# A change to a kernel

A Trainium2 kernel in raw Bass. Each change is traced through the code before it is run; then its result is given, and at the end why.

## The inputs

From the reference program:

~~~python
D_MODEL = 1024
BATCH = 1
SEQ = 512
DEPTH = 1
CTX_LEN = 256
GRID_W = 64
CHUNK = 64
EPS = 1e-6
GLA_HEADS = 4
GLA_DK = 64
GLA_DV = 128
GLA_INNER = GLA_HEADS * GLA_DV
GLA_RANK = 16
GLA_GATE_NORM = 16.0
SSD_HEADS = 8
SSD_P = 64
SSD_N = 64
SSD_GROUPS = 2
SSD_INNER = SSD_HEADS * SSD_P
SSD_CONV_DIM = SSD_INNER + 2 * SSD_GROUPS * SSD_N
CONV_K = 3
D_MIX = GLA_INNER + SSD_INNER
D_FF = -(-8 * D_MODEL // (3 * 256)) * 256
PROJ_SIZES = (GLA_HEADS * GLA_DK, GLA_HEADS * GLA_DK, GLA_INNER, GLA_INNER, 2 * GLA_RANK,
              SSD_INNER, SSD_CONV_DIM, 2 * SSD_HEADS)
D_IN_PROJ = sum(PROJ_SIZES)
PROJ_SPLITS = tuple(int(s) for s in np.cumsum(PROJ_SIZES)[:-1])
DEPTH_2 = 2
N_BRANCH = 4
BRANCH_WIDTH = 256
HEAD_DIM = 64
N_HEADS = BRANCH_WIDTH // HEAD_DIM
MLA_Q_RANK = 256
MLA_KV_RANK = 128
MLA_NOPE_DIM = 64
MLA_ROPE_DIM = 32
MLA_V_DIM = BRANCH_WIDTH // N_HEADS
ROPE_BASE = 10000.0
CONV_CH = BRANCH_WIDTH
CONV_WIDTH = 31
FORGET_BIAS_INIT = 3.0
TOP_K = 2
def setup_inputs(seed=0):
    out = dict(first_inputs(seed))
    for name, value in second_inputs(seed + 1).items():
        if name != "x":
            out[name + "_2"] = value
    return out
def setup_inputs(seed=0):
    import zlib
    import numpy as np
    out = dict(_drawn_inputs(seed))
    spreads = {}
    factors = {'conv_b': 4.02,
     'gla_bg_f': 2.769,
     'gla_bg_b': 2.969,
     'b_gate_2': 8.0,
     'b_forget_2': 56.232,
     'mla_q_norm_2': 8.0,
     'mla_kv_norm_2': 8.0,
     'conv_b_2': 6.546,
     'conv_ln_g_2': 7.291,
     'conv_ln_b_2': 8.0,
     'b_router_group_2': 4.623,
     'b_router_expert_2': 6.121}
    for name, (base, spread) in spreads.items():
        noise = np.random.default_rng([zlib.crc32(name.encode()), seed]).standard_normal(out[name].shape)
        drawn = base * np.exp(spread * noise) if base else spread * noise
        out[name] = jnp.asarray(drawn.astype(out[name].dtype))
    for name, factor in factors.items():
        out[name] = (out[name] * factor).astype(out[name].dtype)
    return out
~~~

## The kernel

This version passes the check below. Parts that the changes do not touch are left out, as marked.

~~~python
from contextlib import ExitStack, contextmanager
import concourse.bass as bass
from concourse import mybir
F32 = mybir.dt.float32
I32 = mybir.dt.int32
U32 = mybir.dt.uint32
ALU = mybir.AluOpType
ACT = mybir.ActivationFunctionType
AX = mybir.AxisListType
P = 128
D = 1024
KD = D // P
LAT, CTX = 512, 256
LT, CT = LAT // P, CTX // P
NT = LT + CT
HB = 512
# ... lines 17 to 23 left out
FT = FF // P
ROWS, GW = LAT // 64, 64
CONV_T = 6
C_Q, C_V, C_R, C_LR, C_Z, C_X, C_DT = 0, 512, 1024, 1536, 1568, 2080, 2848
LAYERS = 2
EPS_B = 1e-5
ALPHA = (2.0 * LAYERS) ** 0.25
H2 = 4
MD = 96
RD = 16
ARENA = 25000
# ... lines 35 to 46 stand in the diff
            return ctx.enter_context(nc.sbuf_tensor(name, shape, dt))
# ... lines 48 to 54 stand in the diff
                spare = [s for n, s in block_sems.items() if n not in taken] if table is layer_sems else []
                if spare:
                    n = next(n for n in block_sems if n not in taken)
                    taken.add(n)
                    table[name] = block_sems[n]
                else:
                    table[name] = ctx.enter_context(nc.semaphore(name if table is not layer_sems else "layer_" + name))
            return table[name]
        taken = set()
        @contextmanager
        def in_layer(engine):
# ... lines 66 to 69 left out
        ps = ctx.enter_context(nc.psum_tensor("banks", [P, 8, HB], F32))
        x_res = sb("x_res", [P, LT, D])
        hT = sb("hT", [P, KD, LAT + CTX])
        ring = sb("ring", [P, SLOTS, KD, HB])
        arena = sb("arena", [P, ARENA])
        ident = sb("ident", [P, P])
        u_le = sb("u_le", [P, P])
        u_ge = sb("u_ge", [P, P])
        u_lt = sb("u_lt", [P, P])
        n_ge = sb("n_ge", [P, P])
        ones = sb("ones", [P, P])
        nones = sb("nones", [P, P])
        causal = sb("causal", [P, P])
        eps_a = sb("eps_a", [P, 1])
        eps_b = sb("eps_b", [P, 1])
        one_c = sb("one_c", [P, 1])
        half_pi = sb("half_pi", [P, 1])
        cols = sb("cols", [P, 96 + 22 + 54])
# ... lines 88 to 103 left out
        def rendezvous(eng, name):
            passed[name] = passed.get(name, 0) + 1
            eng.drain().then_inc(S("stage_done"), 1)
            eng.wait_ge(S("stage_done"), 4 * passed[name])
        def mm(out, pairs):
            pairs = list(pairs)
            for i, (l, r) in enumerate(pairs):
                last = nc.tensor.matmul(out, l, r, start=(i == 0), stop=(i == len(pairs) - 1))
            return last
# ... lines 113 to 120 left out
        def slot(n):
            return ring[:, n % SLOTS, :, :]
        def load(sp, n, it, halves):
            sp.wait_ge(S("chunk_free"), n + 1 + SLOTS * it)
            for dst, src in halves:
                sp.dma_start(dst, src).then_inc(S(f"chunk_in{n % SLOTS}"), 16)
        def landed(pe, n, it):
            pe.wait_ge(S(f"chunk_in{n % SLOTS}"), 32 * (n // SLOTS + 1) + 32 * it)
# ... lines 129 to 133 left out
        def A(at, *shape):
            return cut(at, *shape)[0]
# ... lines 136 to 220 left out
        def mod_act(act):
            act.dma_start(mod_tmp[0:8, :], t["c"][0].rearrange("(k p) -> k p", p=P)).then_inc(S("cond_in"), 16)
            act.dma_start(mod_tmp[8:16, :], t["c_ctx"].rearrange("(k p) -> k p", p=P)).then_inc(S("cond_in"), 16)
            act.dma_start(mod_bias[0:2, :], t["b_mod"].broadcast_to([2, 6 * D])).then_inc(S("small_in"), 16)
# ... lines 225 to 233 left out
            nc.scalar.activation(c_silu, ps[:, 5, 0:16].rearrange("p (r k) -> p k r", r=2), ACT.Silu).then_inc(S("cond_silu"), 1)
            act.wait_ge(S("mod_free"), SLOTS + 12)
            act.dma_start(mod_tmp[0:96, :], mod_row[0:2, :].rearrange("r (k p) -> r k p", p=P)).then_inc(S("mod_turned"), 16)
        def mod_pe(pe):
            pe.sem_inc(S("chunk_free"), SLOTS)
            pe.wait_ge(S("cond_in"), 32)
            nc.tensor.transpose(ps[:, 5, 0:16], mod_tmp[0:16, :], ident[0:16, 0:16]).then_inc(S("cond_acc"), 1)
            pe.wait_ge(S("cond_silu"), 1)
            pe.sem_inc(S("mod_acc"), 1)
            for it, u in rounds(pe, 12, SLOTS):
                landed(pe, N_MOD + u, it)
                pe.wait_ge(S("mod_free"), it * SLOTS + u + 1)
                mm(ps[0:2, u, :], [(c_silu[:, k, :], slot(N_MOD + u)[:, k, :]) for k in range(KD)]).then_inc(S("mod_acc"), 1)
                pe.drain().then_inc(S("chunk_free"), 1)
# ... lines 248 to 251 left out
            nc.tensor.transpose(ps[:, 4, 96:192], mod_tmp[0:96, :], ident[0:96, 0:96]).then_inc(S("cols_acc"), 1)
# ... lines 253 to 257 left out
        def mod_dve(dve):
            V = nc.vector
            dve.wait_ge(S("small_in"), 7 * 16)
            dve.sem_inc(S("mod_free"), SLOTS)
            for it, u in rounds(dve, 12, SLOTS):
                dve.wait_ge(S("mod_acc"), it * SLOTS + u + 2)
                at = bass.ds(it * (SLOTS * HB) + u * HB, HB)
                V.tensor_tensor(mod_row[0:2, at], ps[0:2, u, :], mod_bias[0:2, at], ALU.add).then_inc(S("mod_free"), 1)
# ... lines 266 to 274 left out
            for r, chunk, g in ((0, 1, 0), (1, 1, 0), (0, 4, 8)):
                at = 48 * r + 8 * chunk
# ... lines 277 to 280 left out
        def rms_act(act, name, rows, junk):
# ... lines 282 to 285 left out
            nc.scalar.activation(stat[:, 8:8 + n], stat[:, 0:n], ACT.Sqrt, bias=eps_a[:, :], scale=1.0 / D).then_inc(S(name + "_rms"), 1)
        def rms_dve(dve, name, rows, dst):
# ... lines 288 to 292 left out
            for i, row in enumerate(rows):
                V.tensor_scalar(dst[:, i, :], row, stat[:, 16 + i:17 + i], None, ALU.mult).then_inc(S(name + "_hat"), 1)
        def turn_pe(pe, name, src, tiles, need, bank0=0, nk=KD):
# ... lines 296 to 337 left out
        def proj_pe(pe):
# ... lines 339 to 343 left out
            for c, i, c0, w in row_jobs:
                if c != chunk:
                    if chunk >= 0:
                        pe.drain().then_inc(S("chunk_free"), 1)
                    landed(pe, N_IN + c, 0)
                    chunk = c
                mm(ps[:, bank(), 0:w], [(hT[:, k, tok_of(i)], slot(N_IN + c)[:, k, c0:c0 + w]) for k in range(KD)]).then_inc(S("proj_acc"), 1)
                g += 1
            for c, k0, w in col_jobs:
                if c != chunk:
                    pe.drain().then_inc(S("chunk_free"), 1)
# ... lines 355 to 431 left out
        def proj_dve(dve):
# ... lines 433 to 458 left out
            for k in range(CONV_T):
                lat = xbc[:, k, 0:LAT].rearrange("p (a b) -> p a b", b=GW)
                ctxl = xbc[:, k, LAT:LAT + CTX]
                for n, (dy, dx) in enumerate(pairs):
                    wcol = convw_c[:, 6 * (3 * dy + dx) + k:6 * (3 * dy + dx) + k + 1]
                    src = img[:, k, dy:dy + ROWS, dx:dx + GW]
# ... lines 465 to 469 left out
                for dx in range(3):
                    wcol = convw_c[:, 6 * (3 + dx) + k:6 * (3 + dx) + k + 1]
                    src = line[:, k, dx:dx + CTX]
# ... lines 473 to 596 left out
        def ssd_pe(pe):
            m = 0
            for n, (d, i) in enumerate(SCAN):
# ... lines 600 to 606 left out
                mm(ps[:, 2, 8:16], [(ones[:, :], a)]).then_inc(S("ssd_cum"), 1)
                pe.wait_ge(S("ssd_xw"), n + 1)
                mm(ps[:, 5, :], [(xb_tok[:, i, 512:640], s_xw)]).then_inc(S("ssd_bx"), 1)
# ... lines 610 to 735 left out
        def out_pe(pe):
            turn_pe(pe, "o_turn", o_mix, LT, "merged")
            pe.wait_ge(S("o_turn_free"), KD)
            for j in range(2):
# ... lines 740 to 746 left out
                pe.drain().then_inc(S("chunk_free"), 1)
# ... lines 748 to 766 left out
        def up_sp(sp):
            for it, u in rounds(sp, UP, SLOTS):
                n = N_GU + u if not isinstance(it, int) else N_GU + it * SLOTS + u
                r = it if not isinstance(it, int) else 0
                at = bass.ds(it * (SLOTS * 256) + u * 256, 256)
                load(sp, n, r, [(slot(n)[:, :, 256 * h:256 * (h + 1)], t[w][0][:, at].rearrange("(k p) n -> p k n", p=P))
                                for h, w in enumerate(("w_gate", "w_up"))])
        def up_pe(pe):
            pe.wait_ge(S("ffn_turn_free"), KD)
            for it, u in rounds(pe, UP, SLOTS):
# ... lines 777 to 779 left out
                for f in range(2):
                    b = 4 * (u % 2) + 2 * f
                    pe.wait_ge(S("ffn_free"), it * (2 * SLOTS) + 2 * u + f + 1)
                    mm(ps[:, b, :], [(slot(n)[:, k, P * f:P * (f + 1)], hT[:, k, 0:LAT]) for k in range(KD)])
                    mm(ps[:, b + 1, :], [(slot(n)[:, k, 256 + P * f:256 + P * (f + 1)], hT[:, k, 0:LAT]) for k in range(KD)]).then_inc(S("ffn_acc"), 1)
                pe.drain().then_inc(S("chunk_free"), 1)
        def up_act(act):
            for it, u in rounds(act, UP, SLOTS):
                for f in range(2):
# ... lines 789 to 791 left out
                    nc.scalar.activation(ffn_sil[:, f, :], ps[:, 4 * (u % 2) + 2 * f, :], ACT.Silu).then_inc(S("ffn_silu"), 1)
        def up_dve(dve):
            dve.sem_inc(S("ffn_free"), 4)
            for it, u in rounds(dve, UP, SLOTS):
                for f in range(2):
                    g = it * (2 * SLOTS) + 2 * u + f
                    dve.wait_ge(S("ffn_silu"), g + 1)
                    dst = hid[:, bass.ds(g, 1), :].rearrange("p a b -> p (a b)") if not isinstance(it, int) else hid[:, g, :]
                    nc.vector.tensor_tensor(dst, ffn_sil[:, f, :], ps[:, 4 * (u % 2) + 2 * f + 1, :], ALU.mult).then_inc(S("ffn_free"), 1)
        def down_rows(n):
            return ring[:, n % SLOTS, 0:4, :].rearrange("p (f h) n -> p f (h n)", f=2)
# ... lines 803 to 806 left out
        def down_pe(pe):
            for j in range(UP):
# ... lines 809 to 815 left out
                pe.drain().then_inc(S("chunk_free"), 1)
# ... lines 817 to 856 left out
        w_br = A(6144, 4, 2, D)
        merged = A(14336, KD, LAT)
        gate_s = A(18432, 2, LAT)
        gate_t = A(19456, 2, LAT)
        w_rt = A(6144, KD, 36)
# ... lines 862 to 865 left out
        gix = A(6676, LT * 8).bitcast(U32).rearrange("p (a b) -> p a b", a=LT)
        emx = A(6708, LT, 8)
        eix = A(6740, LT * 8).bitcast(U32).rearrange("p (a b) -> p a b", a=LT)
# ... lines 869 to 876 left out
        oh = A(6988, 2, LT, NE)
        ohs = A(7244, LT, NE)
        rank = A(7372, LT, NE)
        cnt = A(7500, NE)
        over_n = A(7532, NE)
        over_end = A(7564, NE)
        over_at = A(7596, NE)
        rt_t = A(7628, 2 * LT, NE)
        r_ = A(7884, 2 * LT)
        o_ = A(7892, 2 * LT)
        q_ = A(7900, 2 * LT)
        b_ = A(7908, 2 * LT)
# ... lines 889 to 909 stand in the diff
        ang = A(272, 3, LT, RD)
        f_bias = sb("f_bias", [P, H2])
        f_log = sb("f_log", [P, LT, H2])
        f_tmp = sb("f_tmp", [P, LT, H2])
# ... lines 914 to 922 stand in the diff
        def rope_pool(pool):
            g = nc.gpsimd
# ... lines 925 to 934 stand in the diff
            nc.scalar.activation(ang[:, 1, :, :], ang[:, 0, :, :], ACT.Abs)
            act.drain()
            nc.scalar.activation(rope[:, 0, :, :], ang[:, 1, :, :], ACT.Sin, scale=-1.0, bias=half_pi[:, :])
        def rope_pe(pe):
            pe.wait_ge(S("pos_float"), 1)
            nc.tensor.transpose(ps[:, 0, 0:LT], pos_f[:, :], ident[0:LT, 0:LT]).then_inc(S("pos_acc"), 1)
        def rope_dve(dve):
            V = nc.vector
            dve.wait_ge(S("pos_in"), 16)
            V.tensor_copy(pos_f[:, :], pos_i[:, :]).then_inc(S("pos_float"), 1)
            dve.wait_ge(S("pos_acc"), 1)
# ... lines 946 to 961 left out
        def at_layer(name, lay):
            return t[name][bass.ds(lay, 1)]
        def layer_consts_act(act, lay):
            rows = [(0, "mla_q_norm_2", 2), (2, "mla_kv_norm_2", 1), (3, "b_gate_2", 32), (97, "conv_b_2", 2),
# ... lines 966 to 981 left out
        def mla_pe(pe, R):
            pe.wait_ge(S("rows_in"), 7 * 16)
            nc.tensor.transpose(ps[:, 7, 0:103], rows_tmp[0:103, :], ident[0:103, 0:103]).then_inc(S("c2_acc"), 1)
            pe.sem_inc(S("x_ready"), LT)
            turn_pe(pe, "x_turn", x_res, LT, "x_ready")
            pe.wait_ge(S("x_turn_free"), KD)
            landed(pe, N_Z0, R)
            for i in range(LT):
                mm(ps[:, 2 + i, 0:420], [(hT[:, k, tok_of(i)], slot(N_Z0)[:, k, 0:420]) for k in range(KD)]).then_inc(S("z0_acc"), 1)
            pe.drain().then_inc(S("chunk_free"), 1)
# ... lines 992 to 994 left out
            for i in range(LT):
                mm(ps[:, 2 + i, 0:384], [(cq_t[:, k, tok_of(i)], slot(N_UQ)[:, k, 0:384]) for k in range(2)]).then_inc(S("uq_acc"), 1)
            for i in range(LT):
                pe.wait_ge(S("uq_free"), i + 1)
                mm(ps[:, 2 + i, :], [(ckv_t[:, tok_of(i)], slot(N_UQ)[:, 2, :])]).then_inc(S("uq_acc"), 1)
            pe.drain().then_inc(S("chunk_free"), 1)
            pe.wait_ge(S("roped"), 1)
            for g in range(2 * H2):
                src = (q_raw, k_raw)[g % 2]
# ... lines 1004 to 1009 left out
        def mla_act(act):
# ... lines 1011 to 1029 left out
            def scaled(k, t0, w, src):
                dst = cq_t[:, k, :] if k < 2 else ckv_t
# ... lines 1032 to 1034 left out
            for i in range(LT):
                act.wait_ge(S("uq_acc"), i + 1)
                A_(q_raw[:, i, :, :], ps[:, 2 + i, 0:384].rearrange("p (h d) -> p h d", h=H2), ACT.Copy).then_inc(S("uq_free"), 1)
# ... lines 1038 to 1044 left out
            for g in range(2 * H2):
                act.wait_ge(S("mqk_acc"), g + 1)
                A_((mq_t, mk_t)[g % 2][0:MD, g // 2, :], ps[0:MD, 6 + g % 2, :], ACT.Copy).then_inc(S("mqk_free"), 1)
# ... lines 1048 to 1102 left out
        def soft_pe(pe, nm, q, k, v, p, pt, row=None):
            def scores(u):
# ... lines 1105 to 1112 left out
                nc.tensor.matmul(ps[:, u % 2, w - P:w], ident[:, :], causal[:, :], start=False, stop=True).then_inc(S(nm + "_acc"), 1)
# ... lines 1114 to 1133 left out
        def soft_act(act, nm, p, pt, scale, branch):
            def turned(u):
# ... lines 1136 to 1139 left out
                nc.scalar.activation(pt[h % 2][:, 0:i + 1, tok_of(i)], ps[:, 2 + u % 2, 0:(i + 1) * P].rearrange("p (a b) -> p a b", b=P),
                                     ACT.Copy).then_inc(S(nm + "_ptc"), 1)
# ... lines 1142 to 1168 left out
        def pj_pe(pe, R):
# ... lines 1170 to 1174 left out
            for n, tiles in ((N_SB, (0, 1, 2, 3)), (N_VV, None), (N_CV, (2, 3, 0, 1)), (N_FX, (0, 1, 2, 3))):
                landed(pe, n, R)
                for j in tiles or range(LT):
# ... lines 1178 to 1182 left out
                    mm(ps[:, bank(), :], pairs).then_inc(S("pj_acc"), 1)
                    g += 1
                pe.drain().then_inc(S("chunk_free"), 1)
# ... lines 1186 to 1250 left out
        def conv_pe(pe):
            pe.wait_ge(S("cv_full"), 1)
            mm(ps[:, 0, :], [(ones[:, :], c_acc[:, k, :]) for k in range(2)]).then_inc(S("cv_mean"), 1)
            pe.wait_ge(S("cv_sq"), 1)
            mm(ps[:, 1, :], [(ones[:, :], c_sq[:, k, :]) for k in range(2)]).then_inc(S("cv_var"), 1)
# ... lines 1256 to 1360 left out
        def gate_pe(pe, R):
            pe.wait_ge(S("wbr_in"), 4 * 16)
            for j in range(8):
                br, half = divmod(j, 2)
                landed(pe, N_GT + j, R)
                for d in range(4):
# ... lines 1367 to 1371 left out
                    mm(ps[:, 4 + g % 4, :], [(w_br[:, br, k, c0:c0 + P], yT[:, br, k, :]) for k in range(2)]).then_inc(S("gt_acc"), 1)
                pe.drain().then_inc(S("chunk_free"), 1)
            pe.wait_ge(S("gt_free"), 32)
            for j in range(2):
                landed(pe, N_WO + j, R)
                for i in range(LT):
                    mm(ps[:, 2 * i + j, :], [(merged[:, k, tok_of(i)], slot(N_WO + j)[:, k, :]) for k in range(KD)]).then_inc(S("wo_acc"), 1)
                pe.drain().then_inc(S("chunk_free"), 1)
# ... lines 1380 to 1390 left out
        def gate_dve(dve):
            V = nc.vector
            for g in range(32):
                j, d = divmod(g, 4)
                dst = merged[:, 4 * (j % 2) + d, :]
# ... lines 1396 to 1409 left out
        def ln_load(act, lay, which):
            act.dma_start(ln_row[:, 0, :], at_layer(which + "_g_2", lay).broadcast_to([P, D])).then_inc(S(which + "_in"), 16)
            act.dma_start(ln_row[:, 1, :], at_layer(which + "_b_2", lay).broadcast_to([P, D])).then_inc(S(which + "_in"), 16)
# ... lines 1413 to 1434 left out
        def route_act(act, lay):
# ... lines 1436 to 1440 left out
            act.dma_start(x_rows.rearrange("(t p) d -> p t d", p=P), x_res[:, :, :]).then_inc(S("rows_out"), 16)
# ... lines 1442 to 1447 left out
        def route_pe(pe):
            pe.sem_inc(S("m_ready"), LT)
            turn_pe(pe, "m_turn", x_res, LT, "m_ready")
            pe.wait_ge(S("m_turn_free"), KD)
# ... lines 1452 to 1458 left out
            mm(ps[:, 3, 128:160], [(ones[:, :], ohs[:, j, :]) for j in range(LT)]).then_inc(S("rank_acc"), 1)
        def route_dve(dve):
            V = nc.vector
            dr = dve.drain
# ... lines 1463 to 1480 left out
            dr()
            V.tensor_tensor(gohm, iota[:, None, 0:4].to_broadcast([P, LT, 4]), gidx[:, :, None].to_broadcast([P, LT, 4]), ALU.is_equal)
            dr()
            V.tensor_tensor(gsel, lg[:, :, 4:36].rearrange("p t (g e) -> p t g e", g=GROUPS),
                            gohm[:, :, :, None].to_broadcast([P, LT, GROUPS, PER_GROUP]), ALU.mult)
            dr()
            V.tensor_reduce(ing, gsel.rearrange("p t g e -> p t e g"), AX.X, ALU.add)
            dr()
            for i in range(LT):
                V.max(emx[:, i, :], ing[:, i, :])
            dr()
# ... lines 1492 to 1498 left out
            dr()
            V.reciprocal(e_w[:, 0, :], e_w[:, 0, :])
            for j in range(2):
                V.scalar_tensor_tensor(eid[:, j, :], gidx, float(PER_GROUP), eid[:, j, :], ALU.mult, ALU.add)
            dr()
            V.tensor_tensor(e_w[:, 0, :], e_w[:, 0, :], grp_p, ALU.mult)
            for j in range(2):
                V.tensor_tensor(oh[:, j, :, :], iota[:, None, :].to_broadcast([P, LT, NE]), eid[:, j, :][:, :, None].to_broadcast([P, LT, NE]), ALU.is_equal)
            dr()
            V.tensor_tensor(e_w[:, 1, :], e_w[:, 1, :], e_w[:, 0, :], ALU.mult)
            V.tensor_tensor(ohs, oh[:, 0, :, :], oh[:, 1, :, :], ALU.add)
            dr().then_inc(S("chosen"), 1)
            dve.wait_ge(S("rank_acc"), 1)
# ... lines 1512 to 1521 stand in the diff
            V.tensor_tensor(over_at, over_end, over_n, ALU.subtract)
            V.tensor_tensor(ove_t, over_end[:, None, :].to_broadcast([P, OVER, NE]), iota[:, 0:OVER][:, :, None].to_broadcast([P, OVER, NE]), ALU.is_le)
            dr()
            V.tensor_reduce(ove_f, ove_t, AX.X, ALU.add)
# ... lines 1526 to 1532 stand in the diff
            dr()
            V.tensor_reduce(r_, rt_t, AX.X, ALU.add)
            dr()
# ... lines 1536 to 1552 stand in the diff
            V.tensor_tensor(o_, o_, b_, ALU.mult)
            dr()
# ... lines 1555 to 1568 stand in the diff
            for j in range(2 * LT):
                g.indirect_dma_start(out=slot_tok, out_offset=bass.IndirectOffsetOnAxis(ap=tab_i[:, j:j + 1], axis=0),
# ... lines 1571 to 1728 stand in the diff
            def body(b, c, n, it):
# ... lines 1730 to 1756 stand in the diff
                                         in_offset=bass.IndirectOffsetOnAxis(ap=row_i[:, j * LT + i:j * LT + i + 1].bitcast(U32), axis=0)).then_inc(S("comb_in"), 16)
        def combine_dve(dve, lay):
            V = nc.vector
            dve.wait_ge(S("comb_in"), 2 * LT * 16 * lay + 2 * LT * 16)
            V.tensor_scalar(x_res[:, :, :], x_res[:, :, :], ALPHA, None, ALU.mult)
            dve.drain()
            for j in range(2):
                for i in range(LT):
                    V.scalar_tensor_tensor(x_res[:, i, :], comb[:, i, j, :], e_w[:, j, i:i + 1], x_res[:, i, :], ALU.mult, ALU.add)
                dve.drain()
        def set_back(eng, name, n, clear=()):
            eng.drain().then_inc(S("all_done"), 1)
            eng.wait_ge(S("all_done"), n * 4 + 4)
            if name == "pool":
                eng.sem_inc(S("clearing"), 1)
                for s in clear:
                    eng.sem_clear(s)
                eng.drain().then_inc(S("set_back"), 1)
            eng.wait_ge(S("set_back"), n + 1)
        @block.sync
        def _(sp):
# ... lines 1778 to 1782 left out
            with in_layer("sp"), sp.Fori(0, LAYERS, 1) as lay:
# ... lines 1784 to 1989 left out
~~~

## The check

Each version is built for the chip and then run in the instruction-level simulator with its race detector on. The run must end, and the outputs must be finite and agree with the reference within bounds. A version can fail by a data race, a semaphore race, a deadlock, NaN or inf, wrong values, a read of memory that it has not written, or a refusal by the build. The simulator fills memory that was never written with NaN and refuses most reads of bytes that still belong to an earlier tile.

## Change 1, to the kernel above

~~~diff
--- before.py
+++ after.py
@@ -35,12 +35,13 @@
 CW = 31
 NE, EF = 32, 256
 GROUPS, PER_GROUP = 4, 8
-XBLK = 40
-OVER = XBLK - NE
+CAP = 80
+OVER = (2 * LAT - 1) // CAP
+XBLK = NE + OVER
 NEG = -1.0e30
 SLOTS = 4
 A_CHUNKS = 12 + 6 + 2 + 11 + 11
-B_CHUNKS = 5 + 1 + 8 + 2 + 2 * XBLK
+B_CHUNKS = 5 + 1 + 8 + 2 + 2 * NE
 def build(nc, t):
     with ExitStack() as ctx:
         def sb(name, shape, dt=F32):
@@ -48,7 +49,7 @@
         ring_sems, block_sems, layer_sems = {}, {}, {}
         inside = {"now": False}
         RING = {"chunk_free", "all_done", "set_back", "clearing", "out_done",
-                "tab_zero", "tab_put", "tab_in", "xg_in0", "xg_in1", "comb_in"} | {f"chunk_in{n}" for n in range(SLOTS)}
+                "tab_zero", "tab_put", "tab_in", "ov_in", "y_fill", "xg_in0", "xg_in1", "comb_in"} | {f"chunk_in{n}" for n in range(SLOTS)}
         def S(name):
             table = ring_sems if name in RING else layer_sems if inside["now"] else block_sems
             if name not in table:
@@ -889,21 +890,23 @@
         tab_i = A(7916, 2 * LT).bitcast(I32)
         row_i = A(7924, 2 * LT).bitcast(I32)
         ove_f = A(7932, OVER)
-        ove_i = A(7940, OVER).bitcast(I32)
-        ove_t = A(7948, OVER, NE)
-        tok_tab = A(8204, XBLK).bitcast(I32)
-        tok_cur = [A(8244, 1).bitcast(I32), A(8245, 1).bitcast(I32)]
-        xg = A(8246, 2, D)
-        xg_t = A(10294, 2, KD, P)
-        e_sil = A(12342, 2, EF)
-        e_h = A(12854, 2, EF)
-        e_ht = A(13366, 2, 2, P)
-        yb = A(13878, 2, D)
-        comb = A(15926, LT, 2, D)
+        ove_i = A(7944, OVER).bitcast(I32)
+        go_f = A(7956, 2)
+        go_i = A(7958, 2).bitcast(I32)
+        ove_t = A(7960, OVER, NE)
+        tok_tab = A(8344, XBLK).bitcast(I32)[0:CAP, :]
+        tok_cur = [A(8388, 1).bitcast(I32)[0:CAP, :], A(8389, 1).bitcast(I32)[0:CAP, :]]
+        xg = A(8392, 2, D)[0:CAP]
+        xg_t = A(10440, 2, KD, CAP)
+        e_sil = A(11720, 2, 2, CAP)
+        e_ht = A(12040, 2, 2, CAP)
+        yb = A(12360, 2, D)[0:CAP]
+        comb = A(14408, LT, 2, D)
         rope = sb("rope", [P, 2, LT, RD])
         iota = sb("iota", [P, NE])
         tok_id = sb("tok_id", [P, LT], I32)
-        zero_i = sb("zero_i", [P, XBLK], I32)
+        zero_i = sb("zero_i", [CAP, XBLK], I32)
+        seen_over = sb("seen_over", [P, 1])
         pos_i = A(0, P)[0:LT, :].bitcast(I32)
         pos_f = A(128, P)[0:LT, :]
         freq = A(256, RD)
@@ -914,9 +917,9 @@
         bn = A(24200, LT, 2, 6)
         mv = A(24300, LT, 2)
         c2 = cols[:, 0:103]
-        slot_tok = nc.dram_tensor("slot_token", [P * XBLK, 1], I32, kind="Internal").ap()
+        slot_tok = nc.dram_tensor("slot_token", [CAP * XBLK, 1], I32, kind="Internal").ap()
         x_rows = nc.dram_tensor("x_rows", [LAT, D], F32, kind="Internal").ap()
-        y_rows = nc.dram_tensor("y_rows", [XBLK * P, D], F32, kind="Internal").ap()
+        y_rows = nc.dram_tensor("y_rows", [XBLK * CAP, D], F32, kind="Internal").ap()
         N_B = A_CHUNKS
         LAYER_ROUNDS = B_CHUNKS // SLOTS
         N_Z0, N_UQ, N_SB, N_VV, N_CV, N_FX, N_GT, N_WO, N_EX = (N_B + j for j in (0, 1, 2, 3, 4, 5, 6, 14, 16))
@@ -925,10 +928,14 @@
             g.iota(iota[:, :], pattern=[[1, NE]], base=0, channel_multiplier=0, allow_small_or_imprecise_dtypes=True)
             g.iota(tok_id[:, :], pattern=[[P, LT]], base=0, channel_multiplier=1)
             g.memset(zero_i[:, :], 0)
+            g.memset(seen_over[:, :], 0.0)
             for j in range(RD):
                 last = g.memset(freq[:, j:j + 1], float(10000.0 ** (-j / RD)))
             pool.drain().then_inc(S("freq_full"), 1)
         def rope_act(act):
+            for at in range(0, OVER * CAP, LAT):
+                n = min(LAT, OVER * CAP - at)
+                act.dma_start(y_rows[NE * CAP + at:NE * CAP + at + n, :], t["x"][0][0:n, :]).then_inc(S("y_fill"), 16)
             act.dma_start(pos_i[:, :], t["positions_2"][0].rearrange("(t p) -> t p", p=P)).then_inc(S("pos_in"), 16)
             act.wait_ge(S("ang_red"), 1)
             nc.scalar.activation(rope[:, 1, :, :], ang[:, 0, :, :], ACT.Sin)
@@ -1512,10 +1519,10 @@
             V.tensor_copy(rank, ps[:, 3, 0:128].rearrange("p (t n) -> p t n", t=LT))
             V.tensor_copy(cnt, ps[:, 3, 128:160])
             dr()
-            V.tensor_scalar(over_n, cnt, 128.5, None, ALU.is_gt)
-            dr()
-            for m in (256.5, 384.5):
-                V.scalar_tensor_tensor(over_n, cnt, m, over_n, ALU.is_gt, ALU.add)
+            V.tensor_scalar(over_n, cnt, CAP + 0.5, None, ALU.is_gt)
+            dr()
+            for m in range(2, (LAT - 1) // CAP + 1):
+                V.scalar_tensor_tensor(over_n, cnt, m * CAP + 0.5, over_n, ALU.is_gt, ALU.add)
                 dr()
             V.tensor_tensor_scan(over_end, ones[:, 0:NE], over_n, 0.0, ALU.mult, ALU.add)
             dr()
@@ -1526,7 +1533,13 @@
             dr()
             V.tensor_scalar(ove_f, ove_f, float(NE - 1), None, ALU.min)
             dr()
-            V.tensor_copy(ove_i, ove_f).then_inc(S("over_ready"), 1)
+            V.tensor_copy(ove_i, ove_f)
+            V.tensor_copy(go_f[:, 0:1], over_end[:, NE - 1:NE])
+            V.tensor_copy(go_f[:, 1:2], seen_over[:, :])
+            dr()
+            V.tensor_copy(go_i, go_f)
+            V.scalar_tensor_tensor(seen_over[:, :], go_f[:, 0:1], 0.5, seen_over[:, :], ALU.is_gt, ALU.add)
+            dr().then_inc(S("over_ready"), 1)
             ohf = oh.rearrange("p j t e -> p j (t e)")
             tf = rt_t.rearrange("p (j t) e -> p j (t e)", j=2)
             V.tensor_tensor(tf, ohf, rank.rearrange("p t e -> p (t e)")[:, None, :].to_broadcast([P, 2, LT * NE]), ALU.mult)
@@ -1536,17 +1549,17 @@
             V.tensor_tensor(rt_t, oh.rearrange("p j t e -> p (j t) e"), over_at[:, None, :].to_broadcast([P, 2 * LT, NE]), ALU.mult)
             dr()
             V.tensor_reduce(o_, rt_t, AX.X, ALU.add)
-            V.tensor_scalar(q_, r_, 127.5, None, ALU.is_gt)
+            V.tensor_scalar(q_, r_, CAP - 0.5, None, ALU.is_gt)
             dr()
             ef = eid.rearrange("p j t -> p (j t)")
             V.tensor_scalar(o_, o_, float(NE - 1), None, ALU.add)
             V.tensor_copy(b_, q_)
             dr()
-            for m in (255.5, 383.5):
-                V.scalar_tensor_tensor(q_, r_, m, q_, ALU.is_gt, ALU.add)
+            for m in range(2, (LAT - 1) // CAP + 1):
+                V.scalar_tensor_tensor(q_, r_, m * CAP - 0.5, q_, ALU.is_gt, ALU.add)
                 dr()
             V.tensor_tensor(o_, o_, q_, ALU.add)
-            V.scalar_tensor_tensor(r_, q_, -float(P), r_, ALU.mult, ALU.add)
+            V.scalar_tensor_tensor(r_, q_, -float(CAP), r_, ALU.mult, ALU.add)
             dr()
             V.tensor_tensor(o_, o_, ef, ALU.subtract)
             dr()
@@ -1555,14 +1568,14 @@
             V.tensor_tensor(b_, o_, ef, ALU.add)
             dr()
             V.scalar_tensor_tensor(q_, r_, float(XBLK), b_, ALU.mult, ALU.add)
-            V.scalar_tensor_tensor(o_, b_, float(P), r_, ALU.mult, ALU.add)
+            V.scalar_tensor_tensor(o_, b_, float(CAP), r_, ALU.mult, ALU.add)
             dr()
             V.tensor_copy(tab_i, q_)
             V.tensor_copy(row_i, o_)
             dr().then_inc(S("placed"), 1)
         def route_pool(pool, lay):
             g = nc.gpsimd
-            g.dma_start(slot_tok.rearrange("(p b) a -> p (b a)", p=P), zero_i[:, :]).then_inc(S("tab_zero"), 16)
+            g.dma_start(slot_tok.rearrange("(p b) a -> p (b a)", p=CAP), zero_i[:, :]).then_inc(S("tab_zero"), 16)
             pool.wait_ge(S("tab_zero"), 16 * lay + 16)
             pool.sem_inc(S("clearing"), 1)
             pool.wait_ge(S("placed"), 1)
@@ -1571,158 +1584,173 @@
                                      in_=tok_id[:, j % LT:j % LT + 1], in_offset=None).then_inc(S("tab_put"), 16)
             pool.wait_ge(S("tab_put"), 2 * LT * 16 * lay + 2 * LT * 16)
             pool.sem_inc(S("clearing"), 1)
-            g.dma_start(tok_tab, slot_tok.rearrange("(p b) a -> p (b a)", p=P)).then_inc(S("tab_in"), 16)
+            g.dma_start(tok_tab, slot_tok.rearrange("(p b) a -> p (b a)", p=CAP)).then_inc(S("tab_in"), 16)
             pool.wait_ge(S("tab_in"), 16 * lay + 16)
             pool.sem_inc(S("clearing"), 1)
             pool.wait_ge(S("rows_out"), 16)
         def ex_up(b):
             return N_EX + max(2 * b - 1, 0)
         def ex_down(b):
-            return N_EX + min(2 * b + 2, 2 * XBLK - 1)
-        def gu_load(sp, n, r, wg, wu):
-            load(sp, n, r, [(slot(n)[:, :, 0:EF], wg.rearrange("a (k p) n -> p (a k) n", p=P)),
-                            (slot(n)[:, :, EF:2 * EF], wu.rearrange("a (k p) n -> p (a k) n", p=P))])
-        def dn_load(sp, n, r, wd):
+            return N_EX + min(2 * b + 2, 2 * NE - 1)
+        def gu_halves(n, wg, wu):
+            return [(slot(n)[:, :, 0:EF], wg.rearrange("a (k p) n -> p (a k) n", p=P)),
+                    (slot(n)[:, :, EF:2 * EF], wu.rearrange("a (k p) n -> p (a k) n", p=P))]
+        def dn_halves(n, wd):
             v = wd.rearrange("a (f p) n -> p (a f) n", p=P)
-            load(sp, n, r, [(down_rows(n)[:, f, :], v[:, f, :]) for f in range(2)])
+            return [(down_rows(n)[:, f, :], v[:, f, :]) for f in range(2)]
+        def over_blocks(eng):
+            eng.wait_ge(S("over_ready"), 1)
+            return eng.value_load(go_i[0:1, 0:1], min_val=0, max_val=OVER)
+        def overflows(eng):
+            return eng.If(over_blocks(eng) > 0)
         def experts_sp(sp, lay, R):
             w = [t[k].rearrange("l e k n -> (l e) k n") for k in ("w_exp_gate_2", "w_exp_up_2", "w_exp_down_2")]
             def up_loads(n, r, e):
-                gu_load(sp, ex_up(n), r, w[0][bass.ds(e, 1)], w[1][bass.ds(e, 1)])
+                load(sp, ex_up(n), r, gu_halves(ex_up(n), w[0][bass.ds(e, 1)], w[1][bass.ds(e, 1)]))
             def down_loads(n, r, e):
-                dn_load(sp, ex_down(n), r, w[2][bass.ds(e, 1)])
-            def over(n):
-                return lay * NE + sp.value_load(ove_i[0:1, bass.ds(n, 1)], min_val=0, max_val=NE - 1)
+                load(sp, ex_down(n), r, dn_halves(ex_down(n), w[2][bass.ds(e, 1)]))
             up_loads(0, R, lay * NE)
             with sp.Fori(0, NE // 2 - 1, 1) as it:
                 for b in (1, 2):
                     up_loads(b, it + R, lay * NE + it * 2 + b)
                     down_loads(b - 1, it + R, lay * NE + it * 2 + (b - 1))
+            n_over = over_blocks(sp)
             up_loads(NE - 1, R, lay * NE + (NE - 1))
             down_loads(NE - 2, R, lay * NE + (NE - 2))
-            sp.wait_ge(S("over_ready"), 1)
-            up_loads(NE, R, over(0))
             down_loads(NE - 1, R, lay * NE + (NE - 1))
-            with sp.Fori(0, OVER // 2 - 1, 1) as it:
-                for b in (1, 2):
-                    up_loads(NE + b, it + R, over(it * 2 + b))
-                    down_loads(NE + b - 1, it + R, over(it * 2 + (b - 1)))
-            up_loads(XBLK - 1, R, over(OVER - 1))
-            down_loads(XBLK - 2, R, over(OVER - 2))
-            down_loads(XBLK - 1, R, over(OVER - 1))
+            with sp.If(n_over > 0):
+                sp.wait_ge(S("chunk_free"), N_B + B_CHUNKS + SLOTS + SLOTS * R)
+                sp.sem_inc(S("ov_dn"), 1)
+                with sp.Fori(0, OVER, 1) as k:
+                    e = lay * NE + sp.value_load(ove_i[0:1, bass.ds(k, 1)], min_val=0, max_val=NE - 1)
+                    sp.wait_ge(S("ov_dn"), k + 1)
+                    for dst, src in gu_halves(0, w[0][bass.ds(e, 1)], w[1][bass.ds(e, 1)]) + dn_halves(1, w[2][bass.ds(e, 1)]):
+                        sp.dma_start(dst, src).then_inc(S("ov_w"), 16)
+                sp.wait_ge(S("ov_dn"), OVER + 1)
+                sp.sem_inc(S("ov_end"), 1)
         def steps(eng, body, first, last):
             first()
-            with eng.Fori(0, (XBLK - 2) // 2, 1) as it:
+            with eng.Fori(0, NE // 2 - 1, 1) as it:
                 for u in range(2):
                     body(it * 2 + (u + 1), (u + 1) % 2, u + 1, it)
             last()
         def experts_pe(pe, lay, R):
-            ps_x = ps[:, 0:2, :].rearrange("p a (b n) -> p (a b) n", n=P)
-            def turn_x(b, c, n, it):
-                pe.wait_ge(S(f"xg_in{c}"), 16 * (n // 2 + 1) + 16 * it + 8 * XBLK * lay)
-                if not (isinstance(b, int) and b == 0):
-                    pe.wait_ge(S("ex_xt"), b)
+            def turn_rows(c):
                 for k in range(KD):
-                    last = nc.tensor.transpose(ps_x[:, k, :], xg[:, c, k * P:(k + 1) * P], ident[:, :])
-                last.then_inc(S("ex_tx"), 1)
+                    last = nc.tensor.transpose(ps[:, k // 4, (k % 4) * CAP:(k % 4 + 1) * CAP], xg[:, c, k * P:(k + 1) * P], ident[0:CAP, 0:CAP])
+                return last
+            def gate_up(c, w):
+                for m in range(4):
+                    last = mm(ps[:, 2 + c, m * CAP:(m + 1) * CAP], [(w[:, k, m * P:(m + 1) * P], xg_t[:, c, k, :]) for k in range(KD)])
+                return last
+            def rows_out(c, w):
+                for h in range(2):
+                    last = mm(ps[0:CAP, 4 + 2 * c + h, :], [(e_ht[:, c, f, :], w[:, f, h * HB:(h + 1) * HB]) for f in range(2)])
+                return last
+            def turn_x(c, n, it):
+                pe.wait_ge(S(f"xg_in{c}"), 16 * (n // 2 + 1) + 16 * it + 8 * NE * lay)
+                turn_rows(c).then_inc(S("ex_tx"), 1)
             def up(b, c, n, it):
                 j, r = ex_up(n), R + it
                 landed(pe, j, r)
                 pe.wait_ge(S("ex_xt"), b + 1)
-                if n >= 2 or not isinstance(it, int):
-                    pe.wait_ge(S("ex_hid"), b - 1 + 1)
-                mm(ps[:, 2 + c, :], [(xg_t[:, c, k, :], slot(j)[:, k, :]) for k in range(KD)]).then_inc(S("ex_gu"), 1)
+                gate_up(c, slot(j)).then_inc(S("ex_gu"), 1)
                 pe.drain().then_inc(S("chunk_free"), 1)
-            def turn_h(b, c):
-                pe.wait_ge(S("ex_hid"), b + 1 + 1)
-                if not (isinstance(b, int) and b == 0):
-                    pe.wait_ge(S("ex_ht"), b)
-                for f in range(2):
-                    last = nc.tensor.transpose(ps[:, 4, f * P:(f + 1) * P], e_h[:, c, f * P:(f + 1) * P], ident[:, :])
-                last.then_inc(S("ex_th"), 1)
             def down(b, c, n, it):
                 j, r = ex_down(n), R + it
                 landed(pe, j, r)
-                pe.wait_ge(S("ex_ht"), b + 1)
-                pe.wait_ge(S("ex_yb"), b + 1)
-                for h in range(2):
-                    last = mm(ps[:, 6 + h, :], [(e_ht[:, c, f, :], down_rows(j)[:, f, h * HB:(h + 1) * HB]) for f in range(2)])
-                last.then_inc(S("ex_dn"), 1)
+                pe.wait_ge(S("ex_hid"), b + 1)
+                if n >= 2 or not isinstance(it, int):
+                    pe.wait_ge(S("ex_yb"), b + 1)
+                rows_out(c, down_rows(j)).then_inc(S("ex_dn"), 1)
                 pe.drain().then_inc(S("chunk_free"), 1)
             def first():
-                turn_x(0, 0, 0, 0)
+                turn_x(0, 0, 0)
                 up(0, 0, 0, 0)
-                turn_x(1, 1, 1, 0)
-                turn_h(0, 0)
+                turn_x(1, 1, 0)
             def body(b, c, n, it):
                 up(b, c, n, it)
+                turn_x(1 - c, n + 1, it)
                 down(b - 1, 1 - c, n - 1, it)
-                turn_x(b + 1, 1 - c, n + 1, it)
-                turn_h(b, c)
             def last():
-                b = XBLK - 1
+                b = NE - 1
                 up(b, 1, b, 0)
                 down(b - 1, 0, b - 1, 0)
-                turn_h(b, 1)
                 down(b, 1, b, 0)
             steps(pe, body, first, last)
+            with overflows(pe):
+                pe.wait_ge(S("ex_yb"), NE + 2)
+                with pe.Fori(0, OVER, 1) as k:
+                    pe.wait_ge(S("ov_x"), k + 1)
+                    turn_rows(0).then_inc(S("ov_tx"), 1)
+                    pe.wait_ge(S("ov_xt"), k + 2)
+                    pe.wait_ge(S("ov_w"), 4 * 16 * k + 4 * 16)
+                    gate_up(0, slot(0)).then_inc(S("ov_gu"), 1)
+                    pe.wait_ge(S("ov_hid"), k + 1)
+                    pe.wait_ge(S("ov_yb"), k + 1)
+                    rows_out(0, down_rows(1)).then_inc(S("ov_dn"), 1)
+                pe.wait_ge(S("ov_end"), 1)
         def experts_act(act):
             A_ = nc.scalar.activation
-            xt = xg_t.rearrange("p c k n -> p c (k n)")
+            def copy_turned(c):
+                return A_(xg_t[:, c, :, :].rearrange("p (a k) n -> p a (k n)", a=2), ps[:, 0:2, 0:4 * CAP], ACT.Copy)
+            def silu_gate(c):
+                return A_(e_sil[:, c, :, :].rearrange("p a n -> p (a n)"), ps[:, 2 + c, 0:2 * CAP], ACT.Silu)
+            def put(rows, c):
+                return act.dma_start(y_rows[rows, :], yb[:, c, :])
             def copy_x(b, c, first=False):
                 act.wait_ge(S("ex_tx"), b + 1)
                 if not first:
                     act.wait_ge(S("ex_gu"), b - 1)
-                for a in range(2):
-                    last = A_(xt[:, c, a * HB:(a + 1) * HB], ps[:, a, :], ACT.Copy)
-                last.then_inc(S("ex_xt"), 1)
-            def silu(b, c):
+                copy_turned(c).then_inc(S("ex_xt"), 1)
+            def silu(b, c, first=False):
                 act.wait_ge(S("ex_gu"), b + 1)
-                act.wait_ge(S("ex_hid"), b)
-                A_(e_sil[:, c, :], ps[:, 2 + c, 0:EF], ACT.Silu).then_inc(S("ex_sil"), 1)
-            def copy_h(b, c, first=False):
-                act.wait_ge(S("ex_th"), b + 1)
                 if not first:
-                    act.wait_ge(S("ex_dn"), b - 1)
-                A_(e_ht[:, c, :, :], ps[:, 4, 0:2 * P].rearrange("p (a b) -> p a b", a=2), ACT.Copy).then_inc(S("ex_ht"), 1)
+                    act.wait_ge(S("ex_hid"), b)
+                silu_gate(c).then_inc(S("ex_sil"), 1)
             def store(b, c):
-                act.wait_ge(S("ex_yb"), b + 1 + 1)
-                act.dma_start(y_rows[bass.ds(b * P, P), :], yb[:, c, :]).then_inc(S(f"yb_out{c}"), 16)
+                act.wait_ge(S("ex_yb"), b + 2 + 1)
+                put(bass.ds(b * CAP, CAP), c).then_inc(S(f"yb_out{c}"), 16)
             def first():
                 copy_x(0, 0, True)
-                act.wait_ge(S("ex_gu"), 1)
-                A_(e_sil[:, 0, :], ps[:, 2, 0:EF], ACT.Silu).then_inc(S("ex_sil"), 1)
+                silu(0, 0, True)
                 copy_x(1, 1, True)
-                copy_h(0, 0, True)
             def body(b, c, n, it):
                 silu(b, c)
                 copy_x(b + 1, 1 - c)
-                act.wait_ge(S("ex_th"), b + 1)
-                act.wait_ge(S("ex_dn"), b)
-                A_(e_ht[:, c, :, :], ps[:, 4, 0:2 * P].rearrange("p (a b) -> p a b", a=2), ACT.Copy).then_inc(S("ex_ht"), 1)
                 store(b - 1, 1 - c)
             def last():
-                b = XBLK - 1
+                b = NE - 1
                 silu(b, 1)
-                copy_h(b, 1)
                 store(b - 1, 0)
                 store(b, 1)
             steps(act, body, first, last)
+            with overflows(act):
+                act.sem_inc(S("ov_xt"), 1)
+                with act.Fori(0, OVER, 1) as k:
+                    act.wait_ge(S("ov_tx"), k + 1)
+                    copy_turned(0).then_inc(S("ov_xt"), 1)
+                    act.wait_ge(S("ov_gu"), k + 1)
+                    silu_gate(0).then_inc(S("ov_sil"), 1)
+                    act.wait_ge(S("ov_yb"), k + 2)
+                    put(bass.ds(k * CAP + NE * CAP, CAP), 0).then_inc(S("ov_out"), 16)
         def experts_dve(dve):
             V = nc.vector
+            def hidden(c):
+                return V.tensor_tensor(e_ht[:, c, :, :].rearrange("p a n -> p (a n)"), e_sil[:, c, :, :].rearrange("p a n -> p (a n)"),
+                                       ps[:, 2 + c, 2 * CAP:4 * CAP], ALU.mult)
+            def copy_rows(c):
+                return V.tensor_copy(yb[:, c, :], ps[0:CAP, 4 + 2 * c:6 + 2 * c, :].rearrange("p a n -> p (a n)"))
             def mult(b, c):
                 dve.wait_ge(S("ex_sil"), b + 1)
-                if not isinstance(b, int) or b >= 2:
-                    dve.wait_ge(S("ex_th"), b)
-                V.tensor_tensor(e_h[:, c, :], e_sil[:, c, :], ps[:, 2 + c, EF:2 * EF], ALU.mult).then_inc(S("ex_hid"), 1)
+                hidden(c).then_inc(S("ex_hid"), 1)
             def rows(b, c, n, it):
                 dve.wait_ge(S("ex_dn"), b + 1)
                 if n >= 2 or not isinstance(it, int):
                     dve.wait_ge(S(f"yb_out{c}"), 16 * ((n + 2) // 2) + 16 * it)
-                V.tensor_copy(yb[:, c, :], ps[:, 6:8, :].rearrange("p a n -> p (a n)")).then_inc(S("ex_yb"), 1)
+                copy_rows(c).then_inc(S("ex_yb"), 1)
             def first():
-                dve.sem_inc(S("ex_hid"), 1)
-                dve.sem_inc(S("ex_yb"), 1)
+                dve.sem_inc(S("ex_yb"), 2)
                 for c in range(2):
                     dve.sem_inc(S(f"yb_out{c}"), 16)
                 mult(0, 0)
@@ -1730,27 +1758,50 @@
                 mult(b, c)
                 rows(b - 1, 1 - c, n - 1, it)
             def last():
-                b = XBLK - 1
+                b = NE - 1
                 mult(b, 1)
                 rows(b - 1, 0, b - 1, 0)
                 rows(b, 1, b, 0)
             steps(dve, body, first, last)
+            with overflows(dve):
+                dve.sem_inc(S("ov_yb"), 1)
+                dve.sem_inc(S("ov_out"), 16)
+                dve.wait_ge(S("yb_out0"), 16 * (NE // 2 + 1))
+                with dve.Fori(0, OVER, 1) as k:
+                    dve.wait_ge(S("ov_sil"), k + 1)
+                    hidden(0).then_inc(S("ov_hid"), 1)
+                    dve.wait_ge(S("ov_dn"), k + 2)
+                    dve.wait_ge(S("ov_out"), 16 * k + 16)
+                    copy_rows(0).then_inc(S("ov_yb"), 1)
         def experts_pool(pool):
             g = nc.gpsimd
+            def rows(b, c):
+                g.tensor_copy(tok_cur[c], tok_tab[:, bass.ds(b, 1)] if not isinstance(b, int) else tok_tab[:, b:b + 1])
+                pool.drain()
+                return g.indirect_dma_start(out=xg[:, c, :], out_offset=None, in_=x_rows,
+                                            in_offset=bass.IndirectOffsetOnAxis(ap=tok_cur[c].bitcast(U32), axis=0))
             def gather(b, c, first=False):
                 if not first:
                     pool.wait_ge(S("ex_tx"), b - 1)
-                g.tensor_copy(tok_cur[c], tok_tab[:, bass.ds(b, 1)] if not isinstance(b, int) else tok_tab[:, b:b + 1])
-                pool.drain()
-                g.indirect_dma_start(out=xg[:, c, :], out_offset=None, in_=x_rows,
-                                     in_offset=bass.IndirectOffsetOnAxis(ap=tok_cur[c].bitcast(U32), axis=0)).then_inc(S(f"xg_in{c}"), 16)
+                rows(b, c).then_inc(S(f"xg_in{c}"), 16)
             gather(0, 0, True)
             gather(1, 1, True)
-            with pool.Fori(0, XBLK // 2 - 1, 1) as it:
+            with pool.Fori(0, NE // 2 - 1, 1) as it:
                 for c in range(2):
                     gather(it * 2 + (c + 2), c)
+            with overflows(pool):
+                before = pool.value_load(go_i[0:1, 1:2], min_val=0, max_val=LAYERS - 1) * (16 * OVER)
+                pool.wait_ge(S("ex_tx"), NE)
+                with pool.Fori(0, OVER, 1) as k:
+                    pool.wait_ge(S("ov_xt"), k + 1)
+                    pool.sem_inc(S("clearing"), 1)
+                    rows(k + NE, 0).then_inc(S("ov_in"), 16)
+                    pool.wait_ge(S("ov_in"), before + 16 * k + 16)
+                    pool.sem_inc(S("ov_x"), 1)
+                pool.wait_ge(S("ov_out"), 16 * OVER + 16)
+            pool.wait_ge(S("y_fill"), 16 * -(-OVER * CAP // LAT))
             for c in range(2):
-                pool.wait_ge(S(f"yb_out{c}"), 16 * (XBLK // 2 + 1))
+                pool.wait_ge(S(f"yb_out{c}"), 16 * (NE // 2 + 1))
             for i in range(LT):
                 for j in range(2):
                     g.indirect_dma_start(out=comb[:, i, j, :], out_offset=None, in_=y_rows,
~~~

### Trace

1. Hunks in order.
 - Constants: CAP=80, OVER=1023//80=12, XBLK=44, B_CHUNKS=16+64=80.
 - `RING` gains `ov_in`, `y_fill`.
 - The arena map from 7940 on is redrawn; `zero_i` becomes [80,44]; `seen_over` is new.
 - `slot_tok` and `y_rows` are sized by CAP.
 - `rope_pool` clears `seen_over`; `rope_act` adds the `y_fill` DMAs.
 - `route_dve` gets new thresholds, plus `go_f` and `go_i`.
 - `route_pool` uses 80 rows.
 - The expert code on five engines: banks 0-1 turned x, 2-3 gate/up, 4-7 rows; the `e_h` turn is gone; conditional overflow loops use `ov_*`.

2. Is OVER large enough? The extra blocks of an expert are floor((cnt-1)/80). With cnt at most 512 and 1024 assignments in all, two experts at 512 give 6+6=12. Thresholds m=2..6 reach 480.5 and 479.5, so rank 511 gives q=6 and r=31. Twelve fits exactly.

3. Table indices: q_ = r*44+b, at most 79*44+43=3519, inside 3520. The `(p b)` view with p=80 gives row r, column b, which `tok_tab` loads. o_ = b*80+r matches `y_rows[bass.ds(b * CAP, CAP)]`. Unused table entries stay 0 and gather token 0, so every row of xg is written.

4. Arena: ove_f 7932-7944, ove_i -7956, go_f -7958, go_i -7960, ove_t -8344, tok_tab -8388, tok_cur 8388 and 8389, xg 8392-10440, xg_t -11720, e_sil -12040, e_ht -12360, yb -14408, comb -22600. No overlap among them, and all lie below `bn` at 24200. The separate tensors grow by 20 bytes before padding; the total needs lines left out.

5. Ring chunks: N_EX=42+16=58. ex_up gives 58, 59, 61, ..., 119; ex_down gives 60, 62, ..., 120, then min(64,63) gives 121. Each is used once, and PE frees them in SP's order. LAYER_ROUNDS=20 exactly. Are all slots free before overflow loads? `N_B + B_CHUNKS + SLOTS + SLOTS * R` = 126+4R, the initial 4 plus 122+4R frees, so every chunk was released.

6. Shapes. A turn takes [80,128] with ident [80,80] and writes [128,80]; four fill 320 columns of one bank. gate_up uses a [128,128] stationary operand and [128,80] moving, four groups one after another in one bank. A later start clears bits but not data, and no earlier group is still accumulating. Gate is columns 0:160 and up is 160:320, matching `silu_gate` and `hidden`. rows_out has K=128, M=80, N=512, one bank per matmul. DVE's product has one PSUM input.

7. Removed wait: `up` no longer waits on `ex_hid`. Can up(2) overwrite bank 2 before mult(0) reads it? up(2) waits `ex_xt` 3; ACT gives that after silu(1), which waits `ex_hid` 1, i.e. mult(0). PE's own down(0) also waits `ex_hid` 1. For up(31), down(29) supplies mult(29). The bank is protected.

8. Removed wait: `turn_x` no longer waits on `ex_xt`. turn_x(b+1) follows up(b), which waited `ex_xt` b+1, so copy_x(b) has emptied banks 0-1. xg_in: for n=1 the turn of block 2 on c=0 waits 32+16it+256lay; per layer each parity has 16 gathers, 256 counts. Consistent.

9. e_ht reuse: mult(2) writes e_ht[0] after rows(0) in the previous body, which waited `ex_dn` 1, so down(0) has read it. `ex_yb` starts at 2: down(2) waits 3, which is rows(0); store(0) waits 3, also rows(0); the last store waits 34. yb_out0: rows(30) waits 256=16+15*16; the final 272 includes store 30. Bank pairs 4-5 and 6-7 alternate with the same counts.

10. Overflow, trip k=0. SP increments ov_dn to 1 and loads slots 0 and 1 with four DMAs (64). Pool passes ov_xt 1, gathers, waits ov_in, raises ov_x. PE turns; ACT makes ov_xt 2; PE waits ov_w 64, then ov_gu, ov_sil, ov_hid follow, and rows_out makes ov_dn 2. DVE waits ov_out 16 (its own) and raises ov_yb to 2; ACT stores. k=1: SP needs ov_dn 2, PE ov_yb 2, DVE ov_out 32. k=11: ov_dn 13, ov_out 208. No circular wait. One transfer set is in flight per semaphore, so partial DMA counts cannot mix.

11. Entry hazards: PE waits `ex_yb` 34, covering banks 2, 4, 5 and e_ht[0]; DVE waits yb_out0 272, covering yb[0]; Pool waits ex_tx 32 before tok_cur[0] and xg[0]. SP's last access precedes ov_end, which PE awaits before leaving. `ov_in` is never cleared, so its base is `before`; seen_over is 0 or 1 at layer 1, giving 0 or 192. go_f takes the old seen_over before the drained update, which is the right base.

12. Who writes go_i before it is read? `V.tensor_copy(go_i, go_f)` then `dr().then_inc(S("over_ready"), 1)`, and `over_blocks` waits it on every engine. seen_over gets its memset before `freq_full`; DVE's wait on that is in a part left out. The Skill does not say whether every sequencer can load a value from SBUF; nothing printed forbids it.

13. y_fill: 960 rows in pieces of 512 and 448, so 32 counts, and Pool waits 32 before combining. This covers never-written overflow rows when the If is skipped. Are overflow stores ordered after the fill? ACT issues both to y_rows[2560:] and has no y_fill wait in between; Pool's wait comes later. The Trainium skill's DMA page, on completion order, says that two DMAs on one queue are not ordered by issue. In layer 1 Pool's earlier wait and set_back order them. In layer 0, an expert with more than 80 tokens would make both DRAM writes run, and their order is not traced here.

14. Is that path run? 1024 assignments over 32 experts average 32; 80 is 2.5 times that. The router biases are scaled by 4.623 and 6.121, so skew is possible, but the counts cannot be formed from the printed text. If no expert in layer 0 exceeds 80, the store is never issued.

15. Semaphores: eleven layer names come in, `ex_th` and `ex_ht` go. Layer names take spare block semaphores first. The total of 256 and the clear list rest on parts left out. The added `clearing` increments meet no printed wait.

16. Weighing: arithmetic, shapes, the main pipeline and the overflow handshake all close. The riskiest new access is the layer 0 overflow store over the fill, whose order is not traced here if the guard `overflows(act)` is taken. No certain fault was found. The forecast is a pass, with a data race the main alternative.

Verdict before the run: it passes the check (chance of passing: 69 in 100).

### Result

The version passed the check.

## Why change 1 passed

A near version failed with a semaphore race:

~~~text
SemaphoreRace: Pool (I-7858) clears semaphore 105:layer_over_ready from 1 to 0 and is not ordered after SP (I-548)'s wait for it >= 1, which this update can make false again: on hardware the wait may pass before that, after it, or never.
~~~

From that version to this one:

~~~diff
--- before.py
+++ after.py
@@ -1599,7 +1599,9 @@
             v = wd.rearrange("a (f p) n -> p (a f) n", p=P)
             return [(down_rows(n)[:, f, :], v[:, f, :]) for f in range(2)]
+        def over_blocks(eng):
+            eng.wait_ge(S("over_ready"), 1)
+            return eng.value_load(go_i[0:1, 0:1], min_val=0, max_val=OVER)
         def overflows(eng):
-            eng.wait_ge(S("over_ready"), 1)
-            return eng.If(eng.value_load(go_i[0:1, 0:1], min_val=0, max_val=OVER) > 0)
+            return eng.If(over_blocks(eng) > 0)
         def experts_sp(sp, lay, R):
             w = [t[k].rearrange("l e k n -> (l e) k n") for k in ("w_exp_gate_2", "w_exp_up_2", "w_exp_down_2")]
@@ -1613,8 +1615,9 @@
                     up_loads(b, it + R, lay * NE + it * 2 + b)
                     down_loads(b - 1, it + R, lay * NE + it * 2 + (b - 1))
+            n_over = over_blocks(sp)
             up_loads(NE - 1, R, lay * NE + (NE - 1))
             down_loads(NE - 2, R, lay * NE + (NE - 2))
             down_loads(NE - 1, R, lay * NE + (NE - 1))
-            with overflows(sp):
+            with sp.If(n_over > 0):
                 sp.wait_ge(S("chunk_free"), N_B + B_CHUNKS + SLOTS + SLOTS * R)
                 sp.sem_inc(S("ov_dn"), 1)
@@ -1625,4 +1628,5 @@
                         sp.dma_start(dst, src).then_inc(S("ov_w"), 16)
                 sp.wait_ge(S("ov_dn"), OVER + 1)
+                sp.sem_inc(S("ov_end"), 1)
         def steps(eng, body, first, last):
             first()
@@ -1686,4 +1690,5 @@
                     pe.wait_ge(S("ov_yb"), k + 1)
                     rows_out(0, down_rows(1)).then_inc(S("ov_dn"), 1)
+                pe.wait_ge(S("ov_end"), 1)
         def experts_act(act):
             A_ = nc.scalar.activation
~~~

The riskiest point is SP's wait on `over_ready`, a semaphore that Pool later clears in `set_back`. That routine counts `n * 4 + 4` arrivals. Its callers are left out, but the near version's message shows that SP's wait was not covered.

In the near version SP called `overflows(sp)` after its last weight load. With the branch skipped, no printed SP action after the wait tells another engine that it has passed. Pool's clear from 1 to 0 was therefore unordered with SP's `wait for it >= 1`, as the message says.

Here `n_over = over_blocks(sp)` stands before `up_loads(NE - 1, ...)` and the last two `down_loads`. PE's `landed` waits for those DMAs, so a PE that has finished proves that SP passed its wait. PE's drained arrival at `all_done` then precedes Pool's clear. The rule comes from the message, the chain from the code.

The kernel before change 1 had the same protection: its `over_ready` wait was followed by `up_loads(NE, R, over(0))`, which PE consumed.

Inside the taken branch SP's last act was a wait on `ov_dn`. `sp.sem_inc(S("ov_end"), 1)` and PE's `pe.wait_ge(S("ov_end"), 1)` close the same gap there. The message does not name that pair, and a failure on it is not run.

The trace in hindsight. The forecast was right, but the deciding order was only half examined. Step 11 found it for the taken branch: "SP's last access precedes ov_end, which PE awaits before leaving". Step 12 checked only that `over_ready` comes before the read of `go_i`, never that Pool's later clear follows SP's wait.

Step 10's "k=11: ov_dn 13, ov_out 208" gives the totals that the last trip reaches, 1+12 and 16+16*12, which are what SP and Pool wait for after their loops. DVE's own wait on `ov_out` in that trip is 16*11+16=192.

Step 15 left the clear list to unseen lines. Steps 4, 12 and 14 also rested partly on unseen or unknown facts.

Step 13's doubt about the `y_fill` order in layer 0 is not settled by the pass alone. The pass does not show whether that branch ran, and settles nothing about the chip.

To carry over. When an engine that may not be among those counted before a semaphore clear gains or moves a wait on that semaphore, check that it afterwards does something a counted engine waits for, on the skipped branch as well as the taken one.
